# A change to a kernel

A Trainium2 kernel in raw Bass. Each change is traced through the code before it is run; then its result is given, and at the end why.

## The reference

~~~python
import jax, jax.numpy as jnp
from jax import lax
import numpy as np
D_MODEL = 2048
BATCH = 1
SEQ = 128
DEPTH = 1
DEC_BATCH = 1
DEC_SEQ = 256
PAST_LEN = 128
GRID_W = 64
HEAD_DIM = 128
D_MIX = D_MODEL
D_ATTN = D_MIX // 2
D_CONV = D_MIX - D_ATTN
N_HEADS = D_ATTN // HEAD_DIM
N_KV_HEADS = 2
GQA_GROUP = N_HEADS // N_KV_HEADS
D_KV = N_KV_HEADS * HEAD_DIM
CONV_WIDTH = 3
N_EXPERTS = 16
EC_CAPACITY_FACTOR = 2
D_FF_EXPERT = D_MODEL // 2
Q_BLOCK = 128
ROPE_THETA = 10000.0
RMS_EPS = 1e-6
D_IN_PROJ = D_ATTN + 2 * D_KV + 3 * D_CONV
N_MOD = 6
kernel_name = "hybrid_attn_shortconv_ec_moe_dit_step"
def rms_norm(x, g):
    xf = x.astype(jnp.float32)
    y = xf * lax.rsqrt(jnp.mean(xf * xf, axis=-1, keepdims=True) + RMS_EPS)
    return (y * g.astype(jnp.float32)).astype(x.dtype)
def ada_modulation(cond, w_ada, b_ada):
    m = jax.nn.silu(cond) @ w_ada + b_ada
    return [p[:, None, :] for p in jnp.split(m, N_MOD, axis=-1)]
def axial_rope(x, rows):
    t = jnp.arange(rows * GRID_W)
    row = (t // GRID_W).astype(jnp.float32)
    col = (t % GRID_W).astype(jnp.float32)
    half = HEAD_DIM // 2
    inv_freq = ROPE_THETA ** (-jnp.arange(0, half, 2, dtype=jnp.float32) / half)
    def rotate(xa, pos):
        ang = pos[:, None] * inv_freq[None, :]
        cos = jnp.cos(ang)[None, :, None, :]
        sin = jnp.sin(ang)[None, :, None, :]
        x1, x2 = jnp.split(xa, 2, axis=-1)
        return jnp.concatenate([x1 * cos - x2 * sin, x1 * sin + x2 * cos], axis=-1)
    xf = x.astype(jnp.float32)
    out = jnp.concatenate([rotate(xf[..., :half], row), rotate(xf[..., half:], col)], axis=-1)
    return out.astype(x.dtype)
def block_attention(q, k, v):
    B, T = q.shape[0], q.shape[1]
    nb = T // Q_BLOCK
    qb = q.reshape(B, nb, Q_BLOCK, N_KV_HEADS, GQA_GROUP, HEAD_DIM).transpose(1, 0, 2, 3, 4, 5)
    scale = HEAD_DIM ** -0.5
    def one_block(qblk):
        s = jnp.einsum('bqkgd,bskd->bkgqs', qblk, k).astype(jnp.float32) * scale
        p = jax.nn.softmax(s, axis=-1).astype(v.dtype)
        return jnp.einsum('bkgqs,bskd->bqkgd', p, v)
    o = lax.map(one_block, qb)
    return o.transpose(1, 0, 2, 3, 4, 5).reshape(B, T, D_ATTN)
def short_conv(u, w):
    up = jnp.pad(u, ((0, 0), (1, 1), (0, 0)))
    return up[:, :-2] * w[0] + up[:, 1:-1] * w[1] + up[:, 2:] * w[2]
def ec_moe(h, w_router, w_gate, w_up, w_down):
    B, T, D = h.shape
    cap = EC_CAPACITY_FACTOR * T // N_EXPERTS
    logits = jnp.einsum('btd,de->bte', h, w_router).astype(jnp.float32)
    aff = jax.nn.softmax(logits, axis=-1)
    gate, idx = lax.top_k(jnp.swapaxes(aff, 1, 2), cap)
    xs = jax.vmap(lambda hb, ib: hb[ib])(h, idx)
    a = jnp.einsum('becd,edf->becf', xs, w_gate)
    u = jnp.einsum('becd,edf->becf', xs, w_up)
    y = jnp.einsum('becf,efd->becd', jax.nn.silu(a) * u, w_down)
    y = y * gate[..., None].astype(y.dtype)
    return jax.vmap(lambda ib, yb: jnp.zeros((T, D), yb.dtype).at[ib.reshape(-1)].add(yb.reshape(-1, D)))(idx, y)
def trunk_layer(x, cond, ctx_kv, rows, w_ada, b_ada, g_norm1, w_in, g_q, g_k, conv_w,
                g_attn_out, g_conv_out, w_out, g_norm2, w_router, w_gate, w_up, w_down):
    B, T, _ = x.shape
    sh1, sc1, g1, sh2, sc2, g2 = ada_modulation(cond, w_ada, b_ada)
    h = rms_norm(x, g_norm1) * (1 + sc1) + sh1
    proj = h @ w_in
    q, k, v, bg, cg, u = jnp.split(
        proj, [D_ATTN, D_ATTN + D_KV, D_ATTN + 2 * D_KV, D_ATTN + 2 * D_KV + D_CONV,
               D_ATTN + 2 * D_KV + 2 * D_CONV], axis=-1)
    q = rms_norm(q.reshape(B, T, N_HEADS, HEAD_DIM), g_q)
    k = rms_norm(k.reshape(B, T, N_KV_HEADS, HEAD_DIM), g_k)
    v = v.reshape(B, T, N_KV_HEADS, HEAD_DIM)
    if ctx_kv is None:
        attn = block_attention(q, k, v)
    else:
        q = axial_rope(q, rows)
        k = axial_rope(k, rows)
        k_ctx, v_ctx = ctx_kv
        attn = block_attention(q, jnp.concatenate([k_ctx, k], axis=1),
                               jnp.concatenate([v_ctx, v], axis=1))
    conv_out = bg * short_conv(cg * u, conv_w)
    mixed = jnp.concatenate([rms_norm(attn, g_attn_out), rms_norm(conv_out, g_conv_out)], axis=-1)
    x = x + g1 * (mixed @ w_out)
    h2 = rms_norm(x, g_norm2) * (1 + sc2) + sh2
    x = x + g2 * ec_moe(h2, w_router, w_gate, w_up, w_down)
    return x, k, v
def setup_inputs(seed: int = 0) -> dict:
    key = jax.random.key(seed)
    ks = jax.random.split(key, 24)
    f32 = jnp.float32
    nrm = lambda k, shape, s: jax.random.normal(k, shape, f32) * s
    d_in_s = D_MODEL ** -0.5
    return {
        "x_prompt": nrm(ks[0], (BATCH, SEQ, D_MODEL), 1.0),
        "x_sample": nrm(ks[1], (DEC_BATCH, DEC_SEQ, D_MODEL), 1.0),
        "cache_k": nrm(ks[2], (DEC_BATCH, DEPTH, PAST_LEN, N_KV_HEADS, HEAD_DIM), 1.0),
        "cache_v": nrm(ks[3], (DEC_BATCH, DEPTH, PAST_LEN, N_KV_HEADS, HEAD_DIM), 1.0),
        "c": nrm(ks[4], (DEC_BATCH, D_MODEL), 1.0),
        "c_ctx": nrm(ks[5], (D_MODEL,), 1.0),
        "w_ada": nrm(ks[6], (DEPTH, D_MODEL, N_MOD * D_MODEL), 0.5 * d_in_s),
        "b_ada": nrm(ks[7], (DEPTH, N_MOD * D_MODEL), 0.02),
        "g_norm1": 1.0 + nrm(ks[8], (DEPTH, D_MODEL), 0.02),
        "w_in": nrm(ks[9], (DEPTH, D_MODEL, D_IN_PROJ), d_in_s),
        "g_q": 1.0 + nrm(ks[10], (DEPTH, HEAD_DIM), 0.02),
        "g_k": 1.0 + nrm(ks[11], (DEPTH, HEAD_DIM), 0.02),
        "conv_w": nrm(ks[12], (DEPTH, CONV_WIDTH, D_CONV), CONV_WIDTH ** -0.5),
        "g_attn_out": 1.0 + nrm(ks[13], (DEPTH, D_ATTN), 0.02),
        "g_conv_out": 1.0 + nrm(ks[14], (DEPTH, D_CONV), 0.02),
        "w_out": nrm(ks[15], (DEPTH, D_MIX, D_MODEL), D_MIX ** -0.5),
        "g_norm2": 1.0 + nrm(ks[16], (DEPTH, D_MODEL), 0.02),
        "w_router": nrm(ks[17], (DEPTH, D_MODEL, N_EXPERTS), d_in_s),
        "w_gate": nrm(ks[18], (DEPTH, N_EXPERTS, D_MODEL, D_FF_EXPERT), d_in_s),
        "w_up": nrm(ks[19], (DEPTH, N_EXPERTS, D_MODEL, D_FF_EXPERT), d_in_s),
        "w_down": nrm(ks[20], (DEPTH, N_EXPERTS, D_FF_EXPERT, D_MODEL), D_FF_EXPERT ** -0.5),
    }
def reference(x_prompt, x_sample, cache_k, cache_v, c, c_ctx, w_ada, b_ada, g_norm1, w_in,
              g_q, g_k, conv_w, g_attn_out, g_conv_out, w_out, g_norm2, w_router, w_gate,
              w_up, w_down):
    rows = x_sample.shape[1] // GRID_W
    y_prompt = x_prompt
    y_sample = x_sample
    new_k = []
    new_v = []
    for l in range(DEPTH):
        params = (w_ada[l], b_ada[l], g_norm1[l], w_in[l], g_q[l], g_k[l], conv_w[l],
                  g_attn_out[l], g_conv_out[l], w_out[l], g_norm2[l], w_router[l],
                  w_gate[l], w_up[l], w_down[l])
        y_prompt, k_ctx, v_ctx = trunk_layer(y_prompt, c_ctx[None, :], None, 0, *params)
        new_k.append(k_ctx)
        new_v.append(v_ctx)
        y_sample, _, _ = trunk_layer(y_sample, c, (cache_k[:, l], cache_v[:, l]), rows, *params)
    state_k = jnp.stack(new_k, axis=1)
    state_v = jnp.stack(new_v, axis=1)
    return (y_prompt, y_sample, state_k, state_v)
_drawn_inputs = setup_inputs
def setup_inputs(seed=0):
    import zlib
    import numpy as np
    out = dict(_drawn_inputs(seed))
    spreads = {}
    factors = {'g_norm1': 2.997, 'g_q': 8.0, 'g_attn_out': 8.0, 'g_conv_out': 8.0, 'g_norm2': 8.0}
    for name, (base, spread) in spreads.items():
        noise = np.random.default_rng([zlib.crc32(name.encode()), seed]).standard_normal(out[name].shape)
        drawn = base * np.exp(spread * noise) if base else spread * noise
        out[name] = __import__('jax').numpy.asarray(drawn.astype(out[name].dtype))
    for name, factor in factors.items():
        out[name] = (out[name] * factor).astype(out[name].dtype)
    return out
~~~

## The kernel

This version passes the check below. Parts that the changes do not touch are left out, as marked.

~~~python
from contextlib import ExitStack
import numpy as np
import concourse.bass as bass
from concourse import mybir
F32 = mybir.dt.float32
F32R = mybir.dt.float32r
ALU = mybir.AluOpType
ACT = mybir.ActivationFunctionType
AX_X = mybir.AxisListType.X
P = 128
D = 2048
KC = D // P
T_CTX, T_LAT = 128, 256
T = T_CTX + T_LAT
NT = T // P
HD = 128
NH, NKV = 8, 2
GROUP = NH // NKV
D_ATTN = NH * HD
D_CONV = D - D_ATTN
# ... lines 21 to 23 left out
N_MOD = 6
NE = 16
FF = D // 2
FC = FF // P
CAP_CTX, CAP_LAT = 2 * T_CTX // NE, 2 * T_LAT // NE
CAP = CAP_CTX + CAP_LAT
PAIRS = NE // 2
# ... lines 31 to 33 left out
GRID_W = 64
EPS = 1e-6
SCALE = HD ** -0.5
SLOT = 4096
BLK = 512
UC = 256
UNIT = 8 * UC
RAW = 3
# ... lines 42 to 47 stand in the diff
C_ALL = C_IOTA + ES
V_C, V_CTX, V_G1, V_G2, V_GA, V_GC, V_TAP = 0, 16, 32, 48, 64, 72, 80
V_ALL = V_TAP + 3 * CCH
MATS = [("g", 0), ("u", 0), ("g", 1), ("d", 0), ("u", 1), ("d", 1)]
PER_PAIR = 4 * len(MATS)
RING = 8
FIRST_BANKS = [1, 2, 5, 6]
LAST_BANKS = [2, 3, 0, 1]
ORDER = [4, 5, 6, 0, 2, 3, 7, 1]
def build(nc, x_prompt, x_sample, cache_k, cache_v, c, c_ctx, w_ada, b_ada, g_norm1, w_in, g_q, g_k, conv_w,
          g_attn_out, g_conv_out, w_out, g_norm2, w_router, w_gate, w_up, w_down, consts,
          y_prompt, y_sample, state_k, state_v):
    with ExitStack() as ctx:
        def sb(name, shape):
            return ctx.enter_context(nc.sbuf_tensor(name, shape, F32))
        def sem(name):
            return ctx.enter_context(nc.semaphore(name))
# ... lines 65 to 88 left out
        xT = res[:, :].rearrange("p (k t) -> p k t", k=KC)
        hT = hid[:, :].rearrange("p (k t) -> p k t", k=KC)
        mixT = mix[:, :].rearrange("p (k t) -> p k t", k=KC)
        x_rows = mix[:, :].rearrange("p (n d) -> p n d", n=NT)
        h2_rows = x_rows
# ... lines 94 to 97 left out
        at = [0]
# ... lines 99 to 115 left out
        at[0] = cu_at = KC * T - 3 * T
# ... lines 117 to 124 left out
        ssum = [late[:, 2 * T:3 * T], late[:, 3 * T:4 * T]]
        mod_rows = [late[:, 4 * T:4 * T + BANK], kv_flat[:, 0:BANK]]
        ada_buf = [ring[:, 7, 0:D], ring[:, 7, D:2 * D]]
        sq2, ssum2 = sq, ssum[0]
        rt = ring[:, 1, :]
        rstd2 = rt[:, 0:T]
        affT, work, mask, rank = (rt[0:NE, n * T:(n + 1) * T] for n in (1, 2, 3, 4))
        lg = rt[:, 5 * T:5 * T + NT * NE].rearrange("p (n e) -> p n e", n=NT)
        r_small = rt[:, 5 * T + 64:5 * T + 64 + 16]
        lg_parts = rt[:, 6 * T:7 * T]
        top8 = rt[0:NE, 5 * T + 96:5 * T + 96 + 8]
        ident = sb("ident", [P, P])
        iota = sb("iota", [P, ES])
        early = sb("early", [P, 32 * KC + KC * NE + P + 256])
        cond = early[:, 0:32 * KC].rearrange("p (k n) -> p k n", k=KC)
        wr = early[:, 32 * KC:32 * KC + KC * NE].rearrange("p (k e) -> p k e", k=KC)
        ones = early[:, 32 * KC + KC * NE:32 * KC + KC * NE + P]
# ... lines 142 to 147 stand in the diff
        gain = sb("gain", [P, 2, KC, 2])
        stat = sb("stat", [P, 32])
        slotP = sb("slotP", [P, 6 * PAIRS])
        affP = sb("affP", [P, 6 * PAIRS])
        moe_at = [0]
        def moe_piece(n):
            moe_at[0] += n
            assert moe_at[0] <= KC * T
# ... lines 156 to 162 left out
        bank = [psum[:, i, :] for i in range(8)]
        small_in, cache_in, wr_in = sem("small_in"), sem("cache_in"), sem("wr_in")
        x_in = [sem(f"x_in{n}") for n in range(NT)]
        w_landed = [sem(f"w_landed{n}") for n in range(4)]
        w_used = sem("w_used")
        raw_landed = [sem(f"raw_landed{n}") for n in range(RAW)]
        hi_ready, lo_ready, unit_used = sem("hi_ready"), sem("lo_ready"), sem("unit_used")
        h_hi, h_parts_ready = sem("h_hi"), sem("h_parts_ready")
        normed, mix_hi = sem("normed"), sem("mix_hi")
        ada_landed = [sem("ada_landed0"), sem("ada_landed1")]
        ada_free = sem("ada_free")
        moe_landed = [sem(f"moe_landed{n}") for n in range(RING)]
        moe_used = sem("moe_used")
        vec_turned, vec_ready, cond_ready = sem("vec_turned"), sem("vec_ready"), sem("cond_ready")
        x_turned, x_out_dve, x_out_act = sem("x_turned"), sem("x_out_dve"), sem("x_out_act")
        sq_ready, sq_added, sums_done = sem("sq_ready"), sem("sq_added"), sem("sums_done")
        var_ready, std_ready = sem("var_ready"), sem("std_ready")
        gains_ready, mod_rows_out, mod_turned, mod_read = sem("gains_ready"), sem("mod_rows_out"), sem("mod_turned"), sem("mod_read")
        h_dve, h_act = sem("h_dve"), sem("h_act")
        qkv_acc, qkv_out = sem("qkv_acc"), sem("qkv_out")
        conv_acc, conv_out = sem("conv_acc"), sem("conv_out")
        qk_ready, qk_turned, qkT_ready = sem("qk_ready"), sem("qk_turned"), sem("qkT_ready")
        score_done, max_ready, exp_done, prob_ready = sem("score_done"), sem("max_ready"), sem("exp_done"), sem("prob_ready")
        prob_turned, probT_ready, o_done, o_out = sem("prob_turned"), sem("probT_ready"), sem("o_done"), sem("o_out")
        osq_ready, osq_added = sem("osq_ready"), sem("osq_added")
        csq_ready, csq_added = sem("csq_ready"), sem("csq_added")
# ... lines 189 to 195 stand in the diff
        pick_ready, gathered, xs_dve, xs_act = sem("pick_ready"), sem("gathered"), sem("xs_dve"), sem("xs_act")
        give_ready, give_turned, giveT_ready = sem("give_ready"), sem("give_turned"), sem("giveT_ready")
        sil_ready, act_ready, act_turned, actT_ready = sem("sil_ready"), sem("act_ready"), sem("act_turned"), sem("actT_ready")
        y_out, y_last, sent, added = sem("y_out"), sem("y_last"), sem("sent"), sem("added")
        last_turned, last_out = sem("last_turned"), sem("last_out")
        dve_chain = sem("dve_chain")
        state_out, y_stored = sem("state_out"), sem("y_stored")
        ada_rows = w_ada[0]
# ... lines 204 to 213 left out
        U_OUT = 2 * D // UC
# ... lines 215 to 219 left out
        class Chain:
            def __init__(self, eng, s):
                self.eng, self.s, self.n = eng, s, 0
            def link(self, ins):
                self.n += 1
                ins.then_inc(self.s, 1)
                self.eng.wait_ge(self.s, self.n)
        block = ctx.enter_context(nc.Block())
        @block.sync
        def _(sp):
            for n in range(NT):
                src = x_prompt[0] if n == 0 else x_sample[0, (n - 1) * P:n * P, :]
                sp.dma_start(x_rows[:, n, :], src).then_inc(x_in[n], 16)
            sp.wait_ge(small_in, 16 * 11)
            for n in range(4):
                sp.dma_start(ring[:, n, :], ada_rows[n * P:(n + 1) * P, 0:SLOT]).then_inc(w_landed[n], 16)
            with sp.Fori(1, N_ADA1 // 4) as i:
                for n in range(4):
                    sp.wait_ge(w_used, 4 * i + (n - 3))
                    sp.dma_start(ring[:, n, :], ada_rows[bass.ds(i * 4 * P + n * P, P), 0:SLOT]).then_inc(w_landed[n], 16)
            def unit_load(u, src, half, col, more=0):
                if u >= RAW:
                    sp.wait_ge(lo_ready, more + (u - RAW + 1))
                elif u == RAW - 1:
                    sp.wait_ge(w_used, N_ADA1 - 2)
                elif u == 0:
                    sp.wait_ge(w_used, N_ADA1 - 3)
                sp.dma_start(raw_unit(u).rearrange("p (k n) -> p k n", n=UC), src[:, 8 * half:8 * half + 8, bass.ds(col, UC)])\
# ... lines 248 to 250 left out
            with sp.Fori(0, D_CONV // UC) as i:
                for j in range(6):
                    unit_load(U_QKV + j, in_rows, j % 2, i * UC + (o_u, o_c, o_b)[j // 2], 6 * i)
            for j, (b, half) in enumerate(OUT_UNITS):
                unit_load(U_QKV + U_CONV + j, out_rows, half, b * UC)
            def expert_load(pair, q):
# ... lines 257 to 259 left out
                if what == "d":
                    src = down_rows[bass.ds(pair * 2 * FF + e * FF, FF), part * BLK:(part + 1) * BLK].rearrange("(k p) n -> p k n", p=P)
                    dst = dst.rearrange("p (k n) -> p k n", n=BLK)
                else:
                    src = (gate_rows if what == "g" else up_rows)[bass.ds(pair * 2 * D + e * D + part * 512, 512), :]\
                        .rearrange("(k p) n -> p k n", p=P)
                    dst = dst.rearrange("p (k n) -> p k n", k=4)
                sp.dma_start(dst, src).then_inc(moe_landed[slot], 16)
            sp.wait_ge(unit_used, U_QKV + U_CONV)
            for q in range(RING):
                if ORDER[q] == 7:
                    sp.wait_ge(ada_free, 2 + 64)
                if ORDER[q] == 0:
                    sp.wait_ge(lo_ready, U_ALL)
# ... lines 274 to 282 stand in the diff
                    sp.wait_ge(moe_used, PER_PAIR * i + (j + 1))
                    expert_load(i + (j + RING) // PER_PAIR, (j + RING) % PER_PAIR)
            for j in range(PER_PAIR - RING):
                sp.wait_ge(moe_used, PER_PAIR * (PAIRS - 1) + j + 1)
                expert_load(PAIRS - 1, j + RING)
            for q in range(4):
                cols = slice(q * BLK, (q + 1) * BLK)
                sp.wait_ge(last_out, NT * (q + 1))
                sp.dma_start(y_prompt[0, :, cols], y_rows[:, 0, cols]).then_inc(y_stored, 16)
                sp.dma_start(y_sample[0, :, cols].rearrange("(n p) d -> p n d", p=P), y_rows[:, 1:NT, cols]).then_inc(y_stored, 16)
            sp.wait_ge(y_stored, 16 * 8)
        @block.gpsimd
# ... lines 295 to 306 stand in the diff
                return nc.tensor.matmul(out, lhsT, rhs, start=start, stop=stop, skip_group_check=True)
            pe.wait_ge(small_in, 16 * 11)
            nc.tensor.transpose(bank[1][:, 0:V_ALL], vec_rows, ident[0:V_ALL, 0:V_ALL])
            nc.tensor.transpose(bank[2][:, 0:N_MOD * KC], bias_rows, ident[0:N_MOD * KC, 0:N_MOD * KC]).then_inc(vec_turned, 1)
            def turn_groups(groups, src, banks, done, free):
                for g in groups:
                    free(g)
                    for j in range(4):
                        last = nc.tensor.transpose(banks[g % len(banks)][:, j * P:(j + 1) * P], src(g, j), ident[:, :])
                    last.then_inc(done, 1)
# ... lines 317 to 321 left out
            turn_groups(range(12), lambda g, j: x_rows[:, g // 4, (g % 4 * 4 + j) * P:(g % 4 * 4 + j + 1) * P],
                        bank[4:8], x_turned, x_free)
            def ada(out, k, weights, first):
                for j in range(4):
                    last = mm(out[32 * j:32 * j + 32, :], cond[:, k, :], weights[:, j * BLK:(j + 1) * BLK], first, k == KC - 1)
# ... lines 327 to 332 left out
            for k in range(N_ADA1):
                pe.wait_ge(w_landed[k % 4], 16 * (k // 4 + 1))
                for m in range(2):
                    last = ada(bank[m], k, ring[:, k % 4, m * D:(m + 1) * D], k == 0)
                last.then_inc(w_used, 1)
                if k == 4:
                    pe.wait_ge(ada_free, 2)
                    pe.wait_ge(sq_added, KC)
                    mm(bank[3][:, 0:T], ones, ssum1, True, True).then_inc(sums_done, 1)
            for m in range(2):
                pe.wait_ge(mod_rows_out, m + 1)
                turn_mod(bank[2 + m], mod_rows[m])
            def event(n):
                m, k = 2 + n // (KC + 1), n % (KC + 1)
                if k < KC:
                    t = KC * (m - 2) + k
                    if k == 0 and m > 2:
                        pe.wait_ge(mod_read, m)
                    pe.wait_ge(ada_landed[t % 2], 16 * (t // 2 + 1))
                    ada(bank[0], k, ada_buf[t % 2], k == 0).then_inc(ada_free, 1)
                else:
                    pe.wait_ge(mod_rows_out, m + 1)
                    turn_mod(bank[0], mod_rows[0])
            THREE = ((0, 0), (0, 1), (1, 0))
            def weights_tile(u, kk, j, part):
                return w_part(u, part)[:, kk * UC + j * P:kk * UC + (j + 1) * P]
# ... lines 359 to 439 left out
            for s in range(U_CONV):
                u, g = U_QKV + s, s // 2 * 2
                pe.wait_ge(lo_ready, u + 1)
                for j in range(2):
# ... lines 444 to 452 left out
                    if events < EVENTS_FRONT:
                        event(events)
# ... lines 455 to 463 left out
                if s == 21:
                    pe.wait_ge(osq_added, 2 * NH)
                    mm(bank[3][:, 0:T], ones, ssum[0], True, True).then_inc(sums_done, 1)
            def mixed(hh, k):
                return ap[:, hh, k, :] if k < AC else cp[:, hh, k - AC, :]
            for n in range(4):
# ... lines 470 to 472 left out
                for j in range(2):
# ... lines 474 to 480 left out
                    if n == 0 and j == 0:
                        pe.wait_ge(csq_added, CCH)
                        mm(bank[4][:, 0:T], ones, ssum[1], True, True).then_inc(sums_done, 1)
# ... lines 484 to 493 left out
                        elif half:
                            last.then_inc(out_acc, 1)
            with pe.Fori(0, 3) as i:
                out_block(2, 2 * i)
                out_block(3, 2 * i)
            pe.wait_ge(sq2_added, KC - 2)
            mm(bank[3][:, 0:T], ones, ssum2, True, False)
            pe.wait_ge(sq2_ready, KC - 1)
# ... lines 502 to 537 stand in the diff
            for t in range(NT):
                last = nc.tensor.transpose(bank[4][:, t * NE:(t + 1) * NE], rank[:, t * P:(t + 1) * P], ident[0:NE, 0:NE])
            last.then_inc(rank_turned, 1)
            def gather_quarter(q):
                for kk in range(4):
                    k = 4 * q + kk
                    for t in range(NT):
                        last = mm(bank[4 + q][:, kk * PW:(kk + 1) * PW], h2_rows[:, t, k * P:(k + 1) * P],
# ... lines 546 to 551 left out
            def send_chunk(k, b):
                n, o = k // 2 % 2, k // 4 * UC + k % 2 * P
                mm(bank[b][:, 0:T], y_sb[n][:, o:o + P], giveT[n], True, True).then_inc(sent, 1)
            def up_or_gate(slot, what, e, part):
                for kk in range(4):
                    k = 4 * part + kk
                    for half in range(2):
                        off = kk * FF + half * BLK
                        last = mm(bank[0 if what == "g" else 1][ES * half:ES * half + ES, :],
                                  xs[:, k, e * ES:(e + 1) * ES], ring[:, slot, off:off + BLK], k == 0, k == KC - 1)
                return last
            def down(slot, e, part, out):
                for f in range(FC):
                    rows = actT[:, (f % 4) * P + (f // 4) * ES:(f % 4) * P + (f // 4 + 1) * ES]
                    for half in range(2):
                        off = (2 * f + half) * UC
                        row = ES * (half ^ e)
                        last = mm(out[row:row + ES, :], rows, ring[:, slot, off:off + UC], f == 0, f == FC - 1)
# ... lines 570 to 579 left out
            def round_of(i, first=False, last_pair=False):
                for q in range(PER_PAIR):
# ... lines 582 to 590 left out
                    if first and q < 4:
                        for quarter in ([0, 1], [2], [3], [])[q]:
                            gather_quarter(quarter)
                        if q == 0:
                            pe.wait_ge(mod_rows_out, N_MOD)
# ... lines 596 to 616 left out
                    if q == 7:
                        if not first:
                            pe.wait_ge(y_out, 2 * i)
                        else:
                            pe.wait_ge(mod_read, N_MOD)
# ... lines 622 to 649 left out
            pe.wait_ge(rows_out, 12)
# ... lines 651 to 657 left out
        def _(act_e):
            a = act_e
            def copy(out, in_):
                return nc.scalar.activation(out, in_, ACT.Copy)
            a.dma_start(ident[:, :], consts[:, C_ID:C_ID + P]).then_inc(small_in, 16)
            a.dma_start(rope, consts[:, C_ROPE:C_ROPE + 256]).then_inc(small_in, 16)
# ... lines 664 to 670 left out
            a.wait_ge(ada_free, 2)
            nc.scalar.activation(cond[:, :, 0], vecT[:, V_CTX:V_CTX + KC], ACT.Silu)
            nc.scalar.activation(cond[:, :, 1], vecT[:, V_C:V_C + KC], ACT.Silu).then_inc(cond_ready, 1)
            for g in range(1, 12, 2):
                a.wait_ge(x_turned, g + 1)
                t, kk = g // 4, g % 4 * 4
# ... lines 677 to 680 left out
            for k in range(KC):
                if k >= 2:
                    a.wait_ge(sq_added, k - 1)
                nc.scalar.activation(sq1[k % 2], xT[:, k, :], ACT.Square).then_inc(sq_ready, 1)
# ... lines 685 to 690 left out
            def hi_part(u):
# ... lines 692 to 694 left out
                copy(w_part(u, 0), raw_unit(u)).then_inc(hi_ready, 1)
            a.wait_ge(w_used, N_ADA1 - 1)
            hi_part(0)
            a.wait_ge(gains_ready, 1)
            for k in range(1, KC, 2):
                for n, (lo, hi) in enumerate(COLS):
                    last = nc.scalar.activation(xhatT[:, k, lo:hi], xhatT[:, k, lo:hi], ACT.Identity,
                                                scale=gain[:, 0, k, n:n + 1], bias=mod3[:, k, n:n + 1])
                last.then_inc(h_act, 1)
                a.wait_ge(h_dve, k // 2 + 1)
                copy(hp[:, 0, k - 1, :], xhatT[:, k - 1, :]).then_inc(h_hi, 1)
                a.wait_ge(h_act, k // 2 + 1)
                copy(hp[:, 0, k, :], xhatT[:, k, :]).then_inc(h_hi, 1)
# ... lines 708 to 713 left out
            a.dma_start(wr, w_router[0].rearrange("(k p) e -> p k e", p=P)).then_inc(wr_in, 16)
            for u in range(U_QKV):
# ... lines 716 to 719 left out
                if u % 2:
                    b = u // 2
                    for t in range(NT):
# ... lines 723 to 727 left out
                        copy(dst, bank[1 + NT * (b % 2) + t][:, 0:UC]).then_inc(qkv_out, 1)
# ... lines 729 to 733 left out
            for s in range(U_CONV + 1):
# ... lines 735 to 751 left out
                if 0 <= n < 2 * NH:
# ... lines 753 to 756 left out
                    for i in range(tiles):
                        last = nc.scalar.activation(prob[:, i, 0:nk * P], bank[3 + i][:, 0:nk * P], ACT.Exp,
                                                    scale=SCALE, bias=stat[:, 12 + i:13 + i], accum_out=stat[:, 14 + i:15 + i])
                    last.then_inc(exp_done, 1)
                n = s - 5
                if 0 <= n < 2 * NH:
# ... lines 763 to 765 left out
                    if n < NH:
                        last = copy(probT[:, 0, 0:P], bank[5][:, 0:P])
                    else:
                        copy(probT[:, 0:2, :], bank[5][:, :].rearrange("p (j t) -> p j t", j=2))
                        last = copy(probT[:, 2, :], bank[6][:, 0:T_LAT])
                    last.then_inc(probT_ready, 1)
                n = s - 6
                if 0 <= n < 2 * NH:
                    lo, hi = COLS[0 if n < NH else 1]
# ... lines 775 to 777 left out
                    nc.scalar.activation(sq[0][:, lo:hi], mixT[:, n % NH, lo:hi], ACT.Square).then_inc(osq_ready, 1)
# ... lines 779 to 781 left out
                if s == 22:
                    root(ssum[0])
                    a.wait_ge(state_out, 32)
                    for k in range(AC):
                        a.wait_ge(normed, k + 1)
                        copy(ap[:, 0, k, :], mixT[:, k, :]).then_inc(mix_hi, 1)
            root(ssum[1])
            for k in range(CCH):
# ... lines 790 to 792 left out
                copy(cp[:, 0, k, :], mixT[:, AC + k, :]).then_inc(mix_hi, 1)
                if k == 1:
                    hi_part(U_QKV + U_CONV + 2)
            def sq2_chunk(c):
                a.wait_ge(x1_ready, c + 1)
                if c >= 2:
                    a.wait_ge(sq2_added, c - 1)
                nc.scalar.activation(sq2[c % 2], xT[:, c, :], ACT.Square).then_inc(sq2_ready, 1)
            for s in range(1, U_OUT + 1):
                if 1 < s < U_OUT - 1:
                    hi_part(U_QKV + U_CONV + s + 1)
                for chunk in DRAINED[s]:
# ... lines 805 to 824 stand in the diff
                    copy(xs[:, 4 * q:4 * q + 4, :], bank[4 + q][:, :].rearrange("p (k s) -> p k s", k=4)).then_inc(xs_act, 1)
            def silu(i, e, first):
                a.wait_ge(moe_used, PER_PAIR * i + (4 + 8 * e))
                if not (first and e == 0):
                    a.wait_ge(act_turned, 2 * i + e)
                nc.scalar.activation(act, bank[0][:, :], ACT.Silu).then_inc(sil_ready, 1)
            def rows_copy(i, e):
                a.wait_ge(moe_used, PER_PAIR * i + (16 + 8 * e))
                for half in range(2):
                    row = ES * (half ^ e)
                    last = copy(y_sb[half][row:row + ES, :].rearrange("p (b n) -> p b n", b=2), psum[row:row + ES, 2:4, :])
                last.then_inc(y_out, 1)
            def round_of(i, first=False, last_pair=False):
                silu(i, 0, first)
                for e in range(2):
                    a.wait_ge(give_turned, 2 * i + (e + 1))
                    copy(giveT[e], bank[2 + e][:, 0:T]).then_inc(giveT_ready, 1)
# ... lines 842 to 846 left out
            def result_out(q):
                for t in range(NT):
                    a.wait_ge(last_turned, NT * q + t + 1)
                    copy(y_rows[:, t, q * BLK:(q + 1) * BLK], bank[4 + t][:, :]).then_inc(last_out, 1)
            xs_copy(0)
            round_of(0, first=True)
            with a.Fori(1, PAIRS - 1) as i:
                round_of(i)
            round_of(PAIRS - 1, last_pair=True)
            for q in range(4):
                a.wait_ge(moe_used, PER_PAIR * PAIRS - 3 + q)
                for half in range(2):
                    row = ES * (half ^ 1)
                    last = copy(y_sb[half][row:row + ES, q * UC:(q + 1) * UC], bank[LAST_BANKS[q]][row:row + ES, 0:UC])
# ... lines 861 to 865 left out
        def _(v):
            ch = Chain(v, dve_chain)
            tt, ts, stt = nc.vector.tensor_tensor, nc.vector.tensor_scalar, nc.vector.scalar_tensor_tensor
            copy = nc.vector.tensor_copy
            v.wait_ge(vec_turned, 1)
            copy(vecT[:, :], bank[1][:, 0:V_ALL])
            copy(biasT[:, :], bank[2][:, 0:N_MOD * KC]).then_inc(vec_ready, 1)
            for g in range(0, 12, 2):
                v.wait_ge(x_turned, g + 1)
                t, kk = g // 4, g % 4 * 4
                copy(xT[:, kk:kk + 4, t * P:(t + 1) * P], bank[4 + g % 4][:, :].rearrange("p (j t) -> p j t", j=4))\
                    .then_inc(x_out_dve, 1)
            for k in range(KC):
                v.wait_ge(sq_ready, k + 1)
                if k == 0:
                    copy(ssum1, sq1[0]).then_inc(sq_added, 1)
                else:
                    v.wait_ge(sq_added, k)
                    tt(ssum1, ssum1, sq1[k % 2], ALU.add).then_inc(sq_added, 1)
            roots = [0]
            def invert_root(out, sums, n):
                roots[0] += 1
                ts(out, sums, 1.0 / n, EPS, ALU.mult, ALU.add).then_inc(var_ready, 1)
                v.wait_ge(std_ready, roots[0])
                ch.link(nc.vector.reciprocal(out, out))
            v.wait_ge(sums_done, 1)
# ... lines 892 to 896 left out
            def lo_part(u):
                v.wait_ge(hi_ready, u + 1)
                tt(w_part(u, 1), raw_unit(u), w_part(u, 0).bitcast(F32), ALU.subtract).then_inc(lo_ready, 1)
# ... lines 900 to 907 left out
            def gains(which, scale_m, row):
                stt(gain[:, which, :, :], mod3[:, scale_m * KC:(scale_m + 1) * KC, :], 1.0,
                    vecT[:, row:row + KC].unsqueeze(2).to_broadcast([P, KC, 2]), ALU.add, ALU.mult).then_inc(gains_ready, 1)
                v.wait_ge(gains_ready, which + 1)
            v.wait_ge(w_used, N_ADA1)
            for m in range(2):
                copy(mod_rows[m], bank[m][:, :]).then_inc(mod_rows_out, 1)
# ... lines 915 to 923 left out
            for k in range(0, KC, 2):
                if k + 2 < KC:
                    h_even(k + 2)
                for kk in (k, k + 1):
                    v.wait_ge(h_hi, kk + 1)
                    tt(hp[:, 1, kk, :], xhatT[:, kk, :], hp[:, 0, kk, :].bitcast(F32), ALU.subtract).then_inc(h_parts_ready, 1)
# ... lines 930 to 961 left out
            def after_events(lo, hi):
                for n in range(lo, min(hi, EVENTS_FRONT)):
                    m, k = 2 + n // (KC + 1), n % (KC + 1)
                    if k == KC - 1:
                        v.wait_ge(ada_free, 2 + KC * (m - 1))
                        copy(mod_rows[0], bank[0][:, :]).then_inc(mod_rows_out, 1)
# ... lines 968 to 986 left out
            def conv_chunk(b, j):
# ... lines 988 to 992 left out
                if b % 3 == 0:
                    copy(cu[:, j, :], src).then_inc(conv_out, 1)
                elif b % 3 == 1:
                    v.wait_ge(conv_out, 2 * b + j - 1)
                    tt(cu[:, j, :], src, cu[:, j, :], ALU.mult).then_inc(conv_out, 1)
                else:
                    m = b // 3 * 2 + j
                    tt(mixT[:, AC + m, :], src, cv, ALU.mult).then_inc(conv_out, 1)
                    if j == 0:
                        taps(m + 1)
            def csq_add(m):
                v.wait_ge(csq_ready, m + 1)
                if m == 0:
                    copy(ssum[1], sq[1]).then_inc(csq_added, 1)
                else:
                    v.wait_ge(csq_added, m)
                    tt(ssum[1], ssum[1], sq[1], ALU.add).then_inc(csq_added, 1)
            def mix_lo(k):
                v.wait_ge(mix_hi, k + 1)
                parts, n = (ap, k) if k < AC else (cp, k - AC)
                tt(parts[:, 1, n, :], mixT[:, k, :], parts[:, 0, n, :].bitcast(F32), ALU.subtract).then_inc(mix_ready, 1)
            for s in range(U_CONV + 1):
# ... lines 1015 to 1021 left out
                if 0 <= n < 2 * NH:
# ... lines 1023 to 1027 left out
                    ts(stat[:, 12:12 + tiles], stat[:, 10:10 + tiles], -SCALE, None, ALU.mult).then_inc(max_ready, 1)
# ... lines 1029 to 1038 left out
                if 0 <= n < 2 * NH:
                    lo, hi = COLS[0 if n < NH else 1]
                    v.wait_ge(o_done, n + 1)
                    copy(mixT[:, n % NH, lo:hi], bank[7][:, 0:hi - lo]).then_inc(o_out, 1)
                    v.wait_ge(osq_ready, n + 1)
                    if n % NH == 0:
                        copy(ssum[0][:, lo:hi], sq[0][:, lo:hi]).then_inc(osq_added, 1)
                    else:
                        v.wait_ge(osq_added, n)
                        tt(ssum[0][:, lo:hi], ssum[0][:, lo:hi], sq[0][:, lo:hi], ALU.add).then_inc(osq_added, 1)
# ... lines 1049 to 1051 left out
                if s == 22:
                    v.wait_ge(sums_done, 2)
                    invert_root(ssum[0], bank[3][:, 0:T], D_ATTN)
                    for k in range(AC):
                        stt(mixT[:, k, :], mixT[:, k, :], vecT[:, V_GA + k:V_GA + k + 1], ssum[0], ALU.mult, ALU.mult)\
# ... lines 1057 to 1065 left out
            v.wait_ge(sums_done, 3)
            invert_root(ssum[1], bank[4][:, 0:T], D_CONV)
            for k in range(CCH):
                stt(mixT[:, AC + k, :], mixT[:, AC + k, :], vecT[:, V_GC + k:V_GC + k + 1], ssum[1], ALU.mult, ALU.mult)\
# ... lines 1070 to 1075 left out
            ch.link(nc.vector.memset(ssum2, 0.0))
            def x1_chunk(c):
# ... lines 1078 to 1080 left out
                    v.wait_ge(unit_used, U_QKV + U_CONV + (3 + c // 2 if c < 4 else c + 1))
                src = bank[FIRST_BANKS[c] if c < 4 else 1 + c % 2]
                for n, (lo, hi) in enumerate(COLS):
                    last = stt(xT[:, c, lo:hi], src[:, lo:hi], mod3[:, 2 * KC + c, n:n + 1], xT[:, c, lo:hi],
                               ALU.mult, ALU.add)
                last.then_inc(x1_ready, 1)
            def sq2_add(c):
                v.wait_ge(sq2_ready, c + 1)
# ... lines 1089 to 1094 stand in the diff
                        x1_chunk(c)
                if 1 < s < U_OUT - 1:
                    lo_part(U_QKV + U_CONV + s + 1)
                for c in DRAINED[s]:
                    if c % 2 == 0:
                        x1_chunk(c)
# ... lines 1101 to 1127 stand in the diff
            tt(lg, lg, r_small[:, 6:9].unsqueeze(2).to_broadcast([P, NT, NE]), ALU.mult).then_inc(aff_ready, 1)
            v.wait_ge(aff_ready, 1)
            def by_pair(ap):
                return ap[:, 0:6 * PAIRS].rearrange("p (i t e) -> p t i e", t=NT, e=2)
            ch.link(copy(by_pair(affP), lg.rearrange("p t (i e) -> p t i e", e=2)))
            v.wait_ge(aff_turned, 1)
            copy(affT, bank[3][0:NE, 0:T])
            ch.link(copy(work, bank[3][0:NE, 0:T]))
            for cap, (lo, hi) in ((CAP_CTX, COLS[0]), (CAP_LAT, COLS[1])):
                for _ in range(cap // 8):
                    ch.link(nc.vector.max(top8, work[:, lo:hi]))
                    ch.link(nc.vector.match_replace(work[:, lo:hi], top8, work[:, lo:hi], -1.0))
            ch.link(ts(mask, work, 0.0, None, ALU.is_lt))
            for first, (lo, hi) in ((0.0, COLS[0]), (float(CAP_CTX), COLS[1])):
                last = nc.vector.tensor_tensor_scan(rank[:, lo:hi], mask[:, lo:hi], affT[:, lo:hi], first, ALU.add, ALU.bypass)
            ch.link(last)
            ch.link(tt(rank, rank, mask, ALU.mult))
            ts(rank, rank, -1.0, None, ALU.add).then_inc(rank_ready, 1)
            v.wait_ge(rank_turned, 1)
            copy(by_pair(slotP), bank[4][:, 0:NT * NE].rearrange("p (t i e) -> p t i e", t=NT, e=2)).then_inc(routed, 1)
            def make(i):
                six = [P, 6, ES]
                pick3 = pick.rearrange("p (a s) -> p a s", a=6)
                tt(pick3, slotP[:, bass.ds(6 * i, 6)].unsqueeze(2).to_broadcast(six),
                   iota[:, :].unsqueeze(1).to_broadcast(six), ALU.is_equal).then_inc(pick_ready, 1)
                v.wait_ge(pick_ready, i + 1)
                aff = affP[:, bass.ds(6 * i, 6)].rearrange("p (t e) -> p t e", e=2)
                by_tile = pick.rearrange("p (t e s) -> p t e s", t=NT, e=2)
                tt(give[:, :, 0:2 * ES].rearrange("p t (e s) -> p t e s", e=2), by_tile,
                   aff.unsqueeze(3).to_broadcast([P, NT, 2, ES]), ALU.mult)
                last = tt(give[:, :, 2 * ES:], by_tile[:, :, 0, :], aff[:, :, 0:1].to_broadcast([P, NT, ES]), ALU.mult)
                last.then_inc(give_ready, 1)
            def xs_copy(i):
                for q in (1, 3):
                    v.wait_ge(gathered, 4 * i + (q + 1))
                    copy(xs[:, 4 * q:4 * q + 4, :], bank[4 + q][:, :].rearrange("p (k s) -> p k s", k=4)).then_inc(xs_dve, 1)
            def add(k, b):
                for n, (lo, hi) in enumerate(COLS):
                    last = stt(xT[:, k, lo:hi], bank[b][:, lo:hi], mod3[:, 5 * KC + k, n:n + 1], xT[:, k, lo:hi],
                               ALU.mult, ALU.add)
                last.then_inc(added, 1)
            def round_of(i, first=False, last_pair=False):
                for e in range(2):
                    v.wait_ge(sil_ready, 2 * i + (e + 1))
                    v.wait_ge(moe_used, PER_PAIR * i + (8 if e == 0 else 20))
                    tt(act, bank[1][:, :], act, ALU.mult).then_inc(act_ready, 1)
                    if e == 0:
                        if not first:
                            for k in range(KC):
                                v.wait_ge(sent, 16 * i + (k - 15))
                                add(k, 4 + k % 4)
# ... lines 1179 to 1184 left out
                    copy(actT, bank[4][:, :]).then_inc(actT_ready, 1)
            v.wait_ge(routed, 1)
            v.wait_ge(rows_out, 12)
            v.wait_ge(ada_free, 2 + 64)
            make(0)
            copy(act, bank[0][:, :]).then_inc(mod_rows_out, 1)
# ... lines 1191 to 1232 left out
~~~

## The check

Each version is built for the chip and then run in the instruction-level simulator with its race detector on. The run must end, and the outputs must be finite and agree with the reference within bounds. A version can fail by a data race, a semaphore race, a deadlock, NaN or inf, wrong values, a read of memory that it has not written, or a refusal by the build. The simulator fills memory that was never written with NaN and refuses most reads of bytes that still belong to an earlier tile.

## Change 1, to the kernel above

~~~diff
--- before.py
+++ after.py
@@ -42,6 +42,9 @@
 PARTS = 2
 BANK = 512
 COLS = [(0, T_CTX), (T_CTX, T)]
+EXP_AFTER = 5
+H2_POOL = [k for k in range(KC) if k % 3 == 2]
+H2_ACT = [k for k in range(KC) if k % 3 != 2]
 EVENTS = 4 * (KC + 1)
 EVENTS_FRONT = EVENTS - 7
 C_ID, C_ROPE, C_IOTA = 0, P, P + 256
@@ -142,6 +145,10 @@
         rope = early[:, 32 * KC + KC * NE + P:]
         give = early[:, 0:9 * ES].rearrange("p (t s) -> p t s", t=NT)
         pick = early[:, 9 * ES:15 * ES]
+        wr_gain = [rope, ssum[1][:, 0:KC * NE]]
+        wr_gain3 = [w.rearrange("p (k e) -> p k e", k=KC) for w in wr_gain]
+        shift_prod = mod_rows[0][:, 0:KC * NE]
+        shift_sum = mod_rows[0][:, KC * NE:KC * NE + NT * NE].rearrange("p (t e) -> p t e", t=NT)
         vecT = sb("vecT", [P, V_ALL])
         biasT = sb("biasT", [P, N_MOD * KC])
         mod3 = sb("mod", [P, N_MOD * KC, 2])
@@ -189,7 +196,8 @@
         mix_ready = sem("mix_ready")
         out_acc, x1_ready = sem("out_acc"), sem("x1_ready")
         sq2_ready, sq2_added = sem("sq2_ready"), sem("sq2_added")
-        h2n_ready, h2_act, h2_dve = sem("h2n_ready"), sem("h2_act"), sem("h2_dve")
+        h2n_ready, h2_act, h2n_pool, h2_pool = sem("h2n_ready"), sem("h2_act"), sem("h2n_pool"), sem("h2_pool")
+        router_ready = sem("router_ready")
         logits_done, logits_out, logits_turned, shifted, exp2_done, aff_ready = sem("logits_done"), sem("logits_out"), sem("logits_turned"), sem("shifted"), sem("exp2_done"), sem("aff_ready")
         aff_turned, rank_ready, rank_turned, routed = sem("aff_turned"), sem("rank_ready"), sem("rank_turned"), sem("routed")
         rows_turned, rows_out = sem("rows_turned"), sem("rows_out")
@@ -274,9 +282,10 @@
                 if ORDER[q] == 2:
                     sp.wait_ge(unit_used, U_ALL)
                 if ORDER[q] == 3:
-                    sp.wait_ge(sums_done, 4)
+                    sp.wait_ge(logits_done, 1)
                 if ORDER[q] == 1:
                     sp.wait_ge(routed, 1)
+                    sp.wait_ge(h2_pool, len(H2_POOL))
                 expert_load(0, q)
             with sp.Fori(0, PAIRS - 1) as i:
                 for j in range(PER_PAIR):
@@ -295,12 +304,25 @@
         def _(pool):
             nc.gpsimd.memset(ones, 1.0).then_inc(ada_free, 1)
             nc.gpsimd.memset(cond, 0.0).then_inc(ada_free, 1)
+            def ada_load(m, k, j):
+                pool.wait_ge(ada_free, k + (KC * (m - 2) + 1))
+                pool.dma_start(ada_buf[j], ada_rows[bass.ds(k * P, P), m * D:(m + 1) * D]).then_inc(ada_landed[j], 16)
             for m in range(2, N_MOD):
-                with pool.Fori(0, KC // 2) as i:
+                with pool.Fori(0, KC // 2 if m < N_MOD - 1 else KC // 2 - 2) as i:
                     for j in range(2):
-                        pool.wait_ge(ada_free, 2 * i + (KC * (m - 2) + j + 1))
-                        pool.dma_start(ada_buf[j], ada_rows[bass.ds(i * 2 * P + j * P, P), m * D:(m + 1) * D])\
-                            .then_inc(ada_landed[j], 16)
+                        ada_load(m, 2 * i + j, j)
+            pool.wait_ge(gains_ready, 2)
+            pool.wait_ge(h2n_ready, 1)
+            for n, k in enumerate(H2_POOL):
+                nc.gpsimd.tensor_tensor(hT[:, k, :], xT[:, k, :], rstd2, ALU.mult).then_inc(h2n_pool, 1)
+                pool.wait_ge(h2n_pool, n + 1)
+                for c_n, (lo, hi) in enumerate(COLS):
+                    last = nc.gpsimd.tensor_scalar(hT[:, k, lo:hi], hT[:, k, lo:hi], gain[:, 1, k, c_n:c_n + 1],
+                                                   mod3[:, 3 * KC + k, c_n:c_n + 1], ALU.mult, ALU.add)
+                last.then_inc(h2_pool, 1)
+                if n in (0, 3):
+                    for j in range(2):
+                        ada_load(N_MOD - 1, KC - 4 + 2 * (n // 3) + j, j)
         @block.tensor
         def _(pe):
             def mm(out, lhsT, rhs, start, stop):
@@ -502,36 +524,39 @@
             mm(bank[3][:, 0:T], ones, sq2[0], False, False)
             pe.wait_ge(sq2_ready, KC)
             mm(bank[3][:, 0:T], ones, sq2[1], False, True).then_inc(sums_done, 1)
+            pe.wait_ge(router_ready, 1)
+            mm(bank[2][:, 0:NT * NE], ones, shift_sum.rearrange("p t e -> p (t e)"), True, True)
+            for k in range(KC):
+                j = 32 * (k % 4)
+                for n, (lo, hi) in enumerate(COLS):
+                    out = bank[4 if n else 2][j:j + NE, lo + P:hi + P]
+                    last = mm(out, wr_gain3[n][:, k, :], xT[:, k, lo:hi], k < 4, k >= KC - 4)
+            last.then_inc(logits_done, 1)
             event(EVENTS_FRONT)
             event(EVENTS_FRONT + 1)
-            pe.wait_ge(wr_in, 16)
-            for k in range(KC):
-                if k % 3 < 2:
-                    pe.wait_ge(h2_act, k - k // 3 + 1)
-                else:
-                    pe.wait_ge(h2_dve, k // 3 + 1)
-                j = 32 * (k % 4)
-                last = mm(bank[4][j:j + NE, 0:T], wr[:, k, :], hT[:, k, :], k < 4, k >= KC - 4)
-            last.then_inc(logits_done, 1)
-            event(EVENTS_FRONT + 2)
-            event(EVENTS_FRONT + 3)
             def rows_free(g):
+                k = g // NT * 4 + 3
+                if g % NT == 0:
+                    pe.wait_ge(h2_act, sum(n <= k for n in H2_ACT))
+                    pe.wait_ge(h2_pool, sum(n <= k for n in H2_POOL))
                 if g >= 4:
                     pe.wait_ge(rows_out, g - 3)
             def rows_src(g, j):
-                return hT[:, g % 4 * 4 + j, g // 4 * P:(g // 4 + 1) * P]
+                return hT[:, g // NT * 4 + j, g % NT * P:(g % NT + 1) * P]
             rows_banks = [bank[5], bank[6], bank[7], bank[1]]
-            turn_groups(range(1), rows_src, rows_banks, rows_turned, rows_free)
             pe.wait_ge(logits_out, 1)
             for t in range(NT):
                 last = nc.tensor.transpose(bank[3][:, t * P:(t + 1) * P], lg_parts[:, t * P:(t + 1) * P], ident[:, :])
             last.then_inc(logits_turned, 1)
-            turn_groups(range(1, 8), rows_src, rows_banks, rows_turned, rows_free)
+            turn_groups(range(3), rows_src, rows_banks, rows_turned, rows_free)
             pe.wait_ge(aff_ready, 1)
             for t in range(NT):
                 last = nc.tensor.transpose(bank[3][0:NE, t * P:(t + 1) * P], lg[:, t, :], ident[:, :])
             last.then_inc(aff_turned, 1)
-            turn_groups(range(8, 12), rows_src, rows_banks, rows_turned, rows_free)
+            event(EVENTS_FRONT + 2)
+            event(EVENTS_FRONT + 3)
+            turn_groups(range(3, 9), rows_src, rows_banks, rows_turned, rows_free)
+            turn_groups(range(9, 12), rows_src, rows_banks, rows_turned, rows_free)
             event(EVENTS_FRONT + 4)
             event(EVENTS_FRONT + 5)
             pe.wait_ge(rank_ready, 1)
@@ -805,20 +830,20 @@
                     sq2_chunk(chunk)
             root(rstd2)
             a.wait_ge(gains_ready, 2)
-            for k in range(KC):
-                if k % 3 < 2:
-                    a.wait_ge(h2n_ready, k + 1)
-                    for n, (lo, hi) in enumerate(COLS):
-                        last = nc.scalar.activation(hT[:, k, lo:hi], hT[:, k, lo:hi], ACT.Identity,
-                                                    scale=gain[:, 1, k, n:n + 1], bias=mod3[:, 3 * KC + k, n:n + 1])
-                    last.then_inc(h2_act, 1)
-            a.wait_ge(shifted, 1)
-            nc.scalar.activation(lg, lg, ACT.Exp).then_inc(exp2_done, 1)
+            for m, k in enumerate(H2_ACT):
+                a.wait_ge(h2n_ready, m + 1)
+                for n, (lo, hi) in enumerate(COLS):
+                    last = nc.scalar.activation(hT[:, k, lo:hi], hT[:, k, lo:hi], ACT.Identity,
+                                                scale=gain[:, 1, k, n:n + 1], bias=mod3[:, 3 * KC + k, n:n + 1])
+                last.then_inc(h2_act, 1)
+                if m == EXP_AFTER:
+                    a.wait_ge(shifted, 1)
+                    nc.scalar.activation(lg, lg, ACT.Exp).then_inc(exp2_done, 1)
             rows_banks = [bank[5], bank[6], bank[7], bank[1]]
             for g in range(12):
                 a.wait_ge(rows_turned, g + 1)
-                kk = g % 4 * BLK
-                copy(h2_rows[:, g // 4, kk:kk + BLK], rows_banks[g % 4][:, :]).then_inc(rows_out, 1)
+                kk = g // NT * BLK
+                copy(h2_rows[:, g % NT, kk:kk + BLK], rows_banks[g % 4][:, :]).then_inc(rows_out, 1)
             def xs_copy(i):
                 for q in (0, 2):
                     a.wait_ge(gathered, 4 * i + (q + 1))
@@ -1089,6 +1114,16 @@
                 if c:
                     v.wait_ge(sq2_added, c)
                 tt(ssum2, ssum2, sq2[c % 2], ALU.add).then_inc(sq2_added, 1)
+            def router():
+                gains(1, 4, V_G2)
+                v.wait_ge(wr_in, 16)
+                for n in range(2):
+                    tt(wr_gain3[n], wr, gain[:, 1, :, n:n + 1].to_broadcast([P, KC, NE]), ALU.mult)
+                for n in range(2):
+                    ch.link(tt(shift_prod.rearrange("p (k e) -> p k e", k=KC), wr,
+                               mod3[:, 3 * KC:4 * KC, n:n + 1].to_broadcast([P, KC, NE]), ALU.mult))
+                    ch.link(nc.vector.tensor_reduce(shift_sum[:, n, :], shift_prod.rearrange("p (k e) -> p e k", k=KC), AX_X, ALU.add))
+                copy(shift_sum[:, 2, :], shift_sum[:, 1, :]).then_inc(router_ready, 1)
             for s in range(1, U_OUT + 1):
                 for c in DRAINED[s]:
                     if c % 2:
@@ -1101,27 +1136,28 @@
                 for c in DRAINED[s - 1]:
                     if c < KC - 2:
                         sq2_add(c)
-            gains(1, 4, V_G2)
+                if s == 6:
+                    router()
             v.wait_ge(sums_done, 4)
             v.wait_ge(unit_used, U_ALL)
             invert_root(rstd2, bank[3][:, 0:T], D)
             v.wait_ge(x1_ready, KC)
-            for k in range(KC):
-                tt(hT[:, k, :], xT[:, k, :], rstd2, ALU.mult).then_inc(h2n_ready, 1)
-                if k % 3 == 0 and k:
-                    kk = k - 1
-                    v.wait_ge(h2n_ready, k)
-                    for n, (lo, hi) in enumerate(COLS):
-                        last = ts(hT[:, kk, lo:hi], hT[:, kk, lo:hi], gain[:, 1, kk, n:n + 1], mod3[:, 3 * KC + kk, n:n + 1],
-                                  ALU.mult, ALU.add)
-                    last.then_inc(h2_dve, 1)
+            def h2_norm(chunks):
+                for k in chunks:
+                    tt(hT[:, k, :], xT[:, k, :], rstd2, ALU.mult).then_inc(h2n_ready, 1)
+            h2_norm(H2_ACT[:6])
             v.wait_ge(logits_done, 1)
-            copy(lg_parts, bank[4][:, 0:T]).then_inc(logits_out, 1)
+            for n, (lo, hi) in enumerate(COLS):
+                last = tt(lg_parts[:, lo:hi], bank[4 if n else 2][:, lo + P:hi + P], rstd2[:, lo:hi], ALU.mult)
+            last.then_inc(logits_out, 1)
+            h2_norm(H2_ACT[6:8])
             v.wait_ge(logits_turned, 1)
             parts = bank[3][:, 0:T].rearrange("p (t j e) -> p t e j", t=NT, j=4)
             ch.link(nc.vector.tensor_reduce(lg, parts[:, :, 0:NE, :], AX_X, ALU.add))
+            ch.link(tt(lg, lg, bank[2][:, 0:NT * NE].rearrange("p (t e) -> p t e", t=NT), ALU.add))
             ch.link(nc.vector.tensor_reduce(r_small[:, 0:3], lg, AX_X, ALU.max))
             tt(lg, lg, r_small[:, 0:3].unsqueeze(2).to_broadcast([P, NT, NE]), ALU.subtract).then_inc(shifted, 1)
+            h2_norm(H2_ACT[8:])
             v.wait_ge(exp2_done, 1)
             ch.link(nc.vector.tensor_reduce(r_small[:, 3:6], lg, AX_X, ALU.add))
             ch.link(nc.vector.reciprocal(r_small[:, 6:9], r_small[:, 3:6]))
~~~

### Trace

1. The diff, in order.
   - Constants: `EXP_AFTER`, `H2_POOL` = 2,5,8,11,14 and `H2_ACT` = 0,1,3,4,6,7,9,10,12,13,15.
   - Views: `wr_gain` on `rope` and `ssum[1]`; `shift_prod` and `shift_sum` on `mod_rows[0]`.
   - Semaphores: `h2_dve` goes; `h2n_pool`, `h2_pool` and `router_ready` arrive.
   - SP: ring slot 3 waits `logits_done`; slot 1 also waits `h2_pool` 5.
   - Pool: the last four ada loads move among five normalised chunks.
   - PE: logits come straight from `xT` into banks 2 and 4; row turns are regrouped by chunk quarter.
   - ACT: 11 chunks, with Exp after the sixth; row copies re-indexed.
   - DVE: `router()` at `s == 6`, and the `rstd2` scale applied to the logits.

2. View sizes. KC*NE = 256. `rope` starts at 512+256+128 = 896 and is 256 wide. `pick` ends at 15*48 = 720 and does not reach it. `ssum[1]` is late 1152..1536, of which 256 are used. `shift_prod` takes 256 of `mod_rows[0]`, `shift_sum` the next 48; 304 of 512. `sq2` is late 0..768 and `ssum2` 768..1152, so the router's buffers are clear of them.

3. Are old contents still wanted at `s == 6`? `ssum[1]` is last used by DVE's own `stt(... ssum[1] ...)`, ahead in its queue; PE's read of it preceded `sums_done` 3, awaited by DVE. For `mod_rows[0]`, events 0..60 are the front: 50 turns m=4, and 51..60 are m=5, k=0..9. The m=5 row goes through `act`, not `mod_rows[0]`. The turn of m=4 must precede DVE's use of `mod3` rows 4*KC in `gains(1, 4, V_G2)`; DVE's wait for that turn is in left-out lines beside `after_events`, whose printed header covers the front. The rope arithmetic is left out too, but belongs to the attention stage before the output stage.

4. Router links. `gains` waits `gains_ready` 2; `wr_in` 16 guards `wr`. Each product and reduction is linked, so the second product cannot overwrite `shift_prod` under the first reduction. The final copy follows a link and carries `router_ready`. DVE is strict FIFO, so the two `wr_gain3` writes finished earlier as well.

5. Algebra. h2 = x*rstd*gain + shift. The logit is rstd times the sum of (wr*gain)*x, plus the sum of wr*shift. `lg_parts` multiplies by `rstd2` per token, and the ones matmul puts the column sum of `shift_sum` on every partition at t*16+e. Tile 0 uses condition 0; tiles 1 and 2 use condition 1 through the copy. This equals the reference; only fp32 rounding differs.

6. PE before logits: is `xT` final and is bank 2 free? PE has waited `sq2_ready` 16; ACT's square 15 waited `x1_ready` 16. Chunk 15 was read from bank 1+15%2 = 2, so that read is finished and every `xT` chunk is written.

7. PSUM shapes. n=0 gives bank 2 columns 128..256, n=1 bank 4 columns 256..512; both fit in 512. The shift sum sits in bank 2 columns 0..48. Starts at k=0..3 clear bits over the whole bank per quadrant: does that harm the shift sum? The Trainium skill's PSUM page says only bits clear, not data, and nothing accumulates there again. k=4..15 adds in quadrant 32*(k%4), whose bits its own start set.

8. DVE reads all 128 partitions though each quadrant receives 16 rows. Partitions 16..31 need finite old data, since this DVE read takes them too. Bank 2 columns 128..256 hold chunk 15's projection. Bank 4 columns 256..512 were filled by the x transposes, four 128-wide blocks on all partitions, with finite later data. Only e<16 is kept by `parts[:, :, 0:NE, :]`.

9. Bank conflicts. While DVE reads banks 2 and 4, PE runs events into bank 0. While DVE reads bank 3 and bank 2's shift, PE turns rows into banks 5, 6, 7. Bank 3 is rewritten for `lg` only after `aff_ready`. Closed.

10. Pool loads. m=5's loop has six trips, k=0..11; then n=0 loads 12,13 and n=3 loads 14,15. k=12 has t=60 and waits `ada_free` 61, that is 2+59, supplied by event k=10 (`EVENTS_FRONT`, 61). k=13 waits 62, from k=11. Both events need loads 10 and 11, gated by front events k=8 and 9. k=14 and 15 wait 63 and 64, from events k=12 and 13.

11. Could PE and Pool block each other? Groups 0..2 need `h2_act` 3 and `h2_pool` 1; the latter is signalled before Pool stops at load 12, and that load needs only events already behind PE. Group 3 needs 6 and 2, group 6 needs 8 and 4, group 9 needs 11 and 5. k=14 on Pool follows loads 14 and 15, whose events precede group 3. No cycle.

12. ACT and DVE. ACT handles m=0..5 after DVE's first six norms, then waits `shifted`. DVE reaches `shifted` through logits, which need no `hT`, and PE turns the logits before any row group. The three groups before `aff_ready` need just three ACT chunks. DVE issues the last three norms before waiting `exp2_done`. Counts reach 11 on both sides.

13. Pool operands. Two SBUF fp32 inputs, then per-partition scalars; no PSUM. `h2n_ready` 1 orders `rstd2`, final `xT` and freed `hid`, because DVE waited `unit_used` and `x1_ready` first. `h2n_pool` separates the dependent pair. Chunks are disjoint from ACT's.

14. Row order. g//3 picks four chunks and g%3 the tile, on both PE and ACT; banks cycle by g%4 under `rows_out` g-3. MoE buffers in `hid` follow `rows_out` 12.

15. Ring overwrites. Slot 3's new wait follows PE's earlier sums in program order, and matmuls complete in order, so it covers the old reads and the PE reads of `ssum[1]` and `shift_sum`. The definition of `late` is left out. Slot 1 holds `rstd2`; Pool's last read is covered by `h2_pool` 5, and DVE's by `routed`.

16. No fault follows. The riskiest access is PE reading `wr_gain` and `shift_sum` on borrowed storage; `pe.wait_ge(router_ready, 1)` closes its start and, for what lies in ring slot 3, `sp.wait_ge(logits_done, 1)` its end. Residual doubt lies in unprinted placements and rounding near the top-k boundary. The forecast is a pass.

Verdict before the run: it passes the check (chance of passing: 84 in 100).

### Result

The version passed the check.

## Why change 1 passed

A near version gave wrong values:

~~~text
output 0 (1, 128, 2048): relative error 8.148e-01 (under 2e-2 is asked for); farthest at (0, 8, 1511): 101.28050994873047 for -120.78436279296875
output 1 (1, 256, 2048): relative error 9.694e-06 (under 2e-2 is asked for); farthest at (0, 245, 1103): -33.23026657104492 for -33.233787536621094
output 2 (1, 1, 128, 2, 128): relative error 5.979e-07 (under 2e-2 is asked for); farthest at (0, 0, 96, 1, 30): -3.222132921218872 for -3.2221367359161377
output 3 (1, 1, 128, 2, 128): relative error 2.457e-06 (under 2e-2 is asked for); farthest at (0, 0, 36, 0, 116): 13.117744445800781 for 13.117822647094727
~~~

From that version to this one:

~~~diff
--- before.py
+++ after.py
@@ -321,7 +321,7 @@
                                                    mod3[:, 3 * KC + k, c_n:c_n + 1], ALU.mult, ALU.add)
                 last.then_inc(h2_pool, 1)
-                if n in (1, 4):
+                if n in (0, 3):
                     for j in range(2):
-                        ada_load(N_MOD - 1, KC - 4 + 2 * (n // 4) + j, j)
+                        ada_load(N_MOD - 1, KC - 4 + 2 * (n // 3) + j, j)
         @block.tensor
         def _(pe):
@@ -530,5 +530,6 @@
                 j = 32 * (k % 4)
                 for n, (lo, hi) in enumerate(COLS):
-                    last = mm(bank[4][j:j + NE, lo:hi], wr_gain3[n][:, k, :], xT[:, k, lo:hi], k < 4, k >= KC - 4)
+                    out = bank[4 if n else 2][j:j + NE, lo + P:hi + P]
+                    last = mm(out, wr_gain3[n][:, k, :], xT[:, k, lo:hi], k < 4, k >= KC - 4)
             last.then_inc(logits_done, 1)
             event(EVENTS_FRONT)
@@ -553,7 +554,7 @@
                 last = nc.tensor.transpose(bank[3][0:NE, t * P:(t + 1) * P], lg[:, t, :], ident[:, :])
             last.then_inc(aff_turned, 1)
-            turn_groups(range(3, 9), rows_src, rows_banks, rows_turned, rows_free)
             event(EVENTS_FRONT + 2)
             event(EVENTS_FRONT + 3)
+            turn_groups(range(3, 9), rows_src, rows_banks, rows_turned, rows_free)
             turn_groups(range(9, 12), rows_src, rows_banks, rows_turned, rows_free)
             event(EVENTS_FRONT + 4)
@@ -1147,5 +1148,7 @@
             h2_norm(H2_ACT[:6])
             v.wait_ge(logits_done, 1)
-            tt(lg_parts, bank[4][:, 0:T], rstd2, ALU.mult).then_inc(logits_out, 1)
+            for n, (lo, hi) in enumerate(COLS):
+                last = tt(lg_parts[:, lo:hi], bank[4 if n else 2][:, lo + P:hi + P], rstd2[:, lo:hi], ALU.mult)
+            last.then_inc(logits_out, 1)
             h2_norm(H2_ACT[6:8])
             v.wait_ge(logits_turned, 1)
~~~

The place most likely to break was the pair of accumulation groups, one per entry of `COLS`, interleaved inside each k. For every k the loop runs n=0 then n=1, both with `k < 4` as start, on the same quadrant `j = 32 * (k % 4)`.

In the near version both went to `bank[4][j:j + NE, lo:hi]`. The PSUM page gives the rule: a start clears the written-bits of the whole 2 KiB bank on the quadrants written, not just its own columns. So at k=0..3 the n=1 start cleared the bits that n=0 had just set. At k=4..7 the n=0 matmul, without start, overwrote columns 0..128 instead of adding. The context logits lost chunks 0 to 3; the n=1 group kept its bits.

The message fits: output 0 (`y_prompt`) is off by 8.148e-01, while output 1 agrees to 9.694e-06 and outputs 2 and 3, made before the router, agree.

`out = bank[4 if n else 2][j:j + NE, lo + P:hi + P]` gives each group its own bank. The shift sum shares bank 2, but it is complete before k=0, and a start clears bits, not data. DVE reads the same two banks through `bank[4 if n else 2][:, lo + P:hi + P]`.

On a chip. No chip run of this version is shown, and a pass in the simulator leaves that open.

The trace in hindsight. The forecast was right. Steps 6 and 7 bear on the deciding place. Step 7 checks the shift sum against the starts and says each quadrant's bits stay set by "its own start", but it never states that n=0 and n=1 both start in the same quadrant and are safe only because the banks differ.

Step 2 is false about `pick`: it takes ES as 48, and the line that sets ES is left out. The printed code needs 64, because `bank[0 if what == "g" else 1][ES * half:ES * half + ES, :]` starts a matmul output at partition ES, which must be a multiple of 32, and two ES make the 128 columns per chunk that `xs_copy` takes from a 512-column bank. So `pick` ends at 15*64 = 960 and covers the first 64 columns of `rope`, where `wr_gain[0]` lies. It does no harm, because DVE writes `pick` in `make(0)`, after its own `v.wait_ge(logits_done, 1)`. Step 3 rested on left-out lines for DVE's wait on the turned m=4 row and for the rope use; step 8 on the old contents of bank 2 and bank 4; step 15 on the placement of `late`. The pass, with finite agreeing outputs, settles these for the simulator only. Step 16 names borrowed storage as the riskiest access, whereas the near version failed at the bank choice.

To carry over. When two matmul accumulation groups are interleaved in one loop, check that their outputs do not share a PSUM bank and quadrant, because each start clears the written-bits of the whole bank there and the other group's next matmul then overwrites.
